# A change to a kernel

A Trainium2 kernel in Tile for eight cores. Each change is traced through the code before it is run; then its result is given, and at the end why.

## The inputs

From the reference program:

~~~python
D_MODEL = 1024
BATCH = 1
SEQ = 512
DEPTH = 1
CHUNK = 64
PLE_DIM = 256
EPS = 1e-6
D_SGU = 1024
SGU_BLOCK = 128
SGU_HEADS = 8
SGU_HEAD_DIM = D_SGU // SGU_HEADS
D_CONV = 1024
CONV_WIDTH = 31
D_POOL = 1024
POOL_WINDOWS = (2, 4, 8, 16)
POOL_GROUPS = len(POOL_WINDOWS)
POOL_GROUP_DIM = D_POOL // POOL_GROUPS
N_BRANCH = 3
D_IN = 2 * D_SGU + 2 * D_CONV + D_POOL + N_BRANCH * D_MODEL
SPLITS = (2 * D_SGU, 2 * D_SGU + 2 * D_CONV, 2 * D_SGU + 2 * D_CONV + D_POOL)
D_FF = -(-8 * D_MODEL // (3 * 256)) * 256
kernel_name = "hybrid_sgu_conformer_pool_block"
_drawn_inputs = setup_float32
def setup_float32(seed: int = 0) -> dict:
    key = jax.random.key(0)
    ks = jax.random.split(key, 32)
    f32 = jnp.float32
    def nrm(k, shape, scale):
        return jax.random.normal(k, shape, f32) * scale
    def gain(k, shape):
        return 1.0 + 0.05 * jax.random.normal(k, shape, f32)
    L = DEPTH
    return {
        "x": nrm(ks[0], (BATCH, SEQ, D_MODEL), 1.0),
        "p": nrm(ks[1], (DEPTH, BATCH, SEQ, PLE_DIM), 1.0),
        "g_mix_pre": gain(ks[2], (L, D_MODEL)),
        "w_in": nrm(ks[3], (L, D_MODEL, D_IN), D_MODEL ** -0.5),
        "w_sgu_s": nrm(ks[4], (L, SGU_HEADS, SGU_BLOCK, SGU_BLOCK), SGU_BLOCK ** -0.5),
        "b_sgu_s": 1.0 + 0.1 * jax.random.normal(ks[5], (L, SGU_HEADS, SGU_BLOCK), f32),
        "g_sgu_v": gain(ks[6], (L, D_SGU)),
        "b_sgu_v": nrm(ks[7], (L, D_SGU), 0.02),
        "w_sgu_out": nrm(ks[8], (L, D_SGU, D_MODEL), D_SGU ** -0.5),
        "w_dw": nrm(ks[9], (L, CONV_WIDTH, 1, D_CONV), CONV_WIDTH ** -0.5),
        "b_dw": nrm(ks[10], (L, D_CONV), 0.02),
        "g_conv_ln": gain(ks[11], (L, D_CONV)),
        "b_conv_ln": nrm(ks[12], (L, D_CONV), 0.02),
        "w_conv_out": nrm(ks[13], (L, D_CONV, D_MODEL), D_CONV ** -0.5),
        "w_pool": nrm(ks[14], (L, POOL_GROUPS, POOL_GROUP_DIM, POOL_GROUP_DIM), POOL_GROUP_DIM ** -0.5),
        "s_pool": 1.0 + 0.1 * jax.random.normal(ks[15], (L, D_POOL), f32),
        "w_pool_out": nrm(ks[16], (L, D_POOL, D_MODEL), D_POOL ** -0.5),
        "w_out": nrm(ks[17], (L, D_MODEL, D_MODEL), D_MODEL ** -0.5),
        "g_mix_post": gain(ks[18], (L, D_MODEL)),
        "g_ffn_pre": gain(ks[19], (L, D_MODEL)),
        "w_ffn_in": nrm(ks[20], (L, D_MODEL, 2 * D_FF), D_MODEL ** -0.5),
        "w_ffn_out": nrm(ks[21], (L, D_FF, D_MODEL), D_FF ** -0.5),
        "g_ffn_post": gain(ks[22], (L, D_MODEL)),
        "w_ple": nrm(ks[23], (L, PLE_DIM, D_MODEL), PLE_DIM ** -0.5),
        "w_ple_gate": nrm(ks[24], (L, D_MODEL, D_MODEL), D_MODEL ** -0.5),
    }
def setup_float32(seed=0):
    import zlib
    import numpy as np
    out = dict(_drawn_inputs(seed))
    spreads = {}
    factors = {'g_sgu_v': 3.367, 'b_sgu_v': 8.0, 'b_dw': 3.926, 'g_conv_ln': 2.706, 'b_conv_ln': 8.0}
    for name, (base, spread) in spreads.items():
        noise = np.random.default_rng([zlib.crc32(name.encode()), seed]).standard_normal(out[name].shape)
        drawn = base * np.exp(spread * noise) if base else spread * noise
        out[name] = __import__('jax').numpy.asarray(drawn.astype(out[name].dtype))
    for name, factor in factors.items():
        out[name] = (out[name] * factor).astype(out[name].dtype)
    return out
def setup_inputs():
    return {k: jnp.asarray(v).astype(jnp.bfloat16) for k, v in setup_float32(0).items()}
~~~

## The kernel

This version passes the check below. Parts that the changes do not touch are left out, as marked.

~~~python
import numpy as np
import ml_dtypes
from concourse import bass, mybir
BF = mybir.dt.bfloat16
F32 = mybir.dt.float32
I32 = mybir.dt.int32
A = mybir.AluOpType
AF = mybir.ActivationFunctionType
E = mybir.EngineType
X = mybir.AxisListType.X
S8 = ("core_a", "core_b", "hbm")
EPS = 1e-6
def input_shard_spec():
    return {
        "w_sgu_s": (None, S8, None, None),
        "b_sgu_s": (None, S8, None),
        "g_sgu_v": (None, S8),
        "b_sgu_v": (None, S8),
        "w_sgu_out": (None, None, ("core_a", "core_b")),
        "w_dw": (None, None, None, S8),
        "b_dw": (None, S8),
        "g_conv_ln": (None, S8),
        "b_conv_ln": (None, S8),
        "w_conv_out": (None, None, ("core_a", "core_b")),
        "w_pool": (None, ("core_a", "core_b"), None, "hbm"),
        "s_pool": (None, S8),
        "w_pool_out": (None, None, ("core_a", "core_b")),
        "w_ffn_out": (None, S8, None),
    }
def pool_tables():
    tab = np.zeros((8, 128, 3, 128), np.float32)
    j = np.arange(128)[:, None]
    i = np.arange(128)[None, :]
    for core in range(8):
        w = 2 ** (1 + core // 2)
        band = ((j <= i) & (j > i - w)).astype(np.float32)
        eye = (i == j).astype(np.float32)
        tab[core, :, 0] = band / np.minimum(i + 1, w) - eye
        tab[core, :, 1] = band / w - eye
        tab[core, :, 2] = (j - 128 > i - w).astype(np.float32) / w
    return tab
def kernel(tc, ins, outs):
    nc = tc.nc
    V, S, G, T, D = nc.vector, nc.scalar, nc.gpsimd, nc.tensor, nc.sync
    out = outs[0]
    groups = [list(range(8))]
    idx = np.arange(128)
    eye_d = nc.inline_tensor(np.eye(128, dtype=np.float32).astype(ml_dtypes.bfloat16), name="eye_d")
    m4_d = nc.inline_tensor(np.tile(np.eye(32, dtype=np.float32), (4, 1)).astype(ml_dtypes.bfloat16), name="m4_d")
    mask_d = nc.inline_tensor((idx[:, None] % 32 == idx[None, :] % 32).astype(np.float32), name="mask_d")
    sel_d = nc.inline_tensor((idx[:, None] == idx[None, :32]).astype(np.float32), name="sel_d")
    band_d = nc.inline_tensor(pool_tables().astype(ml_dtypes.bfloat16), name="band_d")
    with (
        tc.sbuf_pool(name="sb", bufs=1) as sb,
        tc.psum_pool(name="pm", bufs=6) as pm,
        tc.psum_pool(name="pt", bufs=2) as pt,
        tc.manual_schedule(engines={E.PE, E.Activation, E.DVE, E.Pool, E.SP}),
    ):
        shared = {"fs0": "win4", "fs1": "hsh", "wfo": "hnT", "fgT": "hg0", "h1T": "hg1", "fr0": "ut", "fr1": "vh", "fr2": "mx", "zg0": "mx", "zg1": "th", "z1": "zh", "fg0": "cb", "fg1": "csq",
                  "og20": "ut", "og0": "vh", "og21": "cbT", "og1": "w31", "zt": "xsq0", "zq": "xsq1", "vt": "tg", "pw": "xt2",
                  **{f"f{c}1{i}": f"f{c}0{i}" for c in "tg" for i in range(3)},
                  "bandr": "xt0", "ga": "w_conv_out", "ur": "xt3", "rB": "zh", "wple0": "xt0", "wple1": "xt1", "wpg7": "xt3",
                  **{f"wpg{i}": f"win{s}" for i, s in enumerate((2, 3, 1, 0, 5, 6, 7))}}
        def tile(shape, dt, name):
            return sb.tile(shape, dt, name=name, tag=shared.get(name, name))
        def bank(name):
            return pm.tile([128, 512], F32, name=name, tag="mm")
        def tbank(name):
            return pt.tile([128, 1024], BF, name=name, tag="tp")
        def sbank(name):
            return pt.tile([128, 512], F32, name=name, tag="tp")
        vst_all = tile([128, 8, 8], F32, "vst_all")
        cst_all = tile([128, 8, 8], F32, "cst_all")
        yc_all = tile([128, 8, 256], BF, "yc_all")
        ya_all = tile([128, 8, 256], BF, "ya_all")
        yb_all = tile([128, 8, 256], BF, "yb_all")
        mg_all = [tile([128, 8, 64], BF, f"mg_all{h}") for h in range(2)]
        hn_all = [tile([128, 8, 256], BF, f"hn_all{h}") for h in range(2)]
        f_all = [tile([128, 8, 256], BF, f"f_all{h}") for h in range(2)]
        r2_all = tile([128, 8, 32], F32, "r2_all")
        out_all = [tile([128, 8, 256], BF, f"out_all{h}") for h in range(2)]
        xt = [tile([128, 1024], BF, f"xt{t}") for t in range(4)]
        eye = tile([128, 128], BF, "eye")
        prm = tile([64, 128], BF, "prm")
        gpre = tile([8, 128], BF, "gpre")
        m4 = tile([128, 32], BF, "m4")
        xin = lambda t: ins["x"][0, t * 128:(t + 1) * 128, :]
        epsx = tile([128, 1], F32, "epsx")
        V.memset(epsx[:], EPS)
        scr = tile([128, 1], F32, "scr")
        G.memset(prm[:], 0.0)
        bcr = tile([128, 128], BF, "bcr")
        G.memset(bcr[:], 0.0)
        D.dma_start(out=xt[0][:], in_=xin(0))
        S.dma_start(out=eye[:], in_=eye_d[:, :])
        S.dma_start(out=xt[1][:], in_=xin(1))
        S.dma_start(out=gpre[:], in_=ins["g_mix_pre"][0].rearrange("(a b) -> a b", a=8))
        S.activation(scr[:], epsx[:], AF.Sqrt)
        S.dma_start(out=prm[0:31, :], in_=ins["w_dw"][0, :, 0, :])
        for r, k in ((31, "b_dw"), (32, "g_conv_ln"), (33, "b_conv_ln"), (34, "g_sgu_v"), (35, "b_sgu_v"),
# ... lines 101 to 106 left out
        def load_in(s):
            if s >= 4:
                win[s] = tile([128, 8, 256], BF, f"win{s}")
                D.dma_start(out=win[s][:], in_=w_in_v[:, :, bass.ds((pid // 2) * 256 + s * 1024, 256)])
            else:
                win[s] = tile([128, 8, 128], BF, f"win{s}")
                D.dma_start(out=win[s][:], in_=w_in_v[:, :, bass.ds(pid * 128 + s * 1024, 128)])
# ... lines 114 to 123 left out
        D.dma_start(out=bsB[:], in_=ins["b_sgu_s"][0].to_broadcast([128, 128]))
        mask = tile([128, 128], F32, "mask")
        D.dma_start(out=mask[:], in_=mask_d[:, :])
        sel = tile([128, 32], F32, "sel")
        D.dma_start(out=sel[:], in_=sel_d[:, :])
# ... lines 129 to 134 left out
        wbr, gq, big = {}, {}, {}
        xo = tile([128, 2, 256], BF, "xo")
        po = tile([32, 2, 256], BF, "po")
        FK = (128, 128, 96)
        def load(dst, src, after=None):
            d = D.dma_start(out=dst, in_=src)
            if after is not None:
                tc.add_manual_dep(d.ins, after.ins.name,
                                  mybir.DependencyInfo(mybir.DependencyClass.Sync, mybir.DependencyReason.DATA),
                                  reason="keep the queues free for the exchanges")
        def load_branch(k, after=None):
            wbr[k] = tile([128, 8, 256], BF, k)
            load(wbr[k][:], ins[k][0].rearrange("(j p) n -> p j n", p=128), after)
        def load_own(h, after=None):
            load(xo[:, h, :], ins["x"][0, bass.ds(pid * 64 + h * 32, 32), :].rearrange("t (q f) -> q t f", q=4), after)
        def load_p(h, after=None):
            load(po[:, h, :], ins["p"][0, 0, bass.ds(pid * 64 + h * 32, 32), :], after)
        g3r = tile([8, 128], BF, "g3r")
        g3T = tile([128, 8], F32, "g3T")
        def load_gain(k, after=None):
            gq[k] = tile([128, 256], BF, "q_" + k)
            load(gq[k][:], ins[k][0].rearrange("(q f) -> q f", q=4).unsqueeze(1).to_broadcast([4, 32, 256]), after)
        def load_wo(i, after=None):
            if i == 0:
                big["wo"] = tile([128, 8, 1024], BF, "wo")
            load(big["wo"][:, i * 2:(i + 1) * 2],
                 ins["w_out"][0, i * 256:(i + 1) * 256].rearrange("(j p) n -> p j n", p=128), after)
        def load_wfi(s, after=None):
            if s == 0:
                big["wfi"] = tile([128, 2, 8, 352], BF, "wfi")
            load(big["wfi"][:, s], ins["w_ffn_in"][0].rearrange("(j p) n -> p j n", p=128)
                 [:, :, bass.ds(pid * 352 + s * 2816, 352)], after)
        def load_wfo(after=None):
            big["wfo"] = tile([128, 3, 1024], BF, "wfo")
            load(big["wfo"][:, 0:2], ins["w_ffn_out"][0, 0:256].rearrange("(i p) n -> p i n", p=128), after)
            load(big["wfo"][0:96, 2], ins["w_ffn_out"][0, 256:352])
        epsq = tile([128, 4], F32, "epsq")
        for i, e in enumerate((EPS, 4 * EPS, EPS / 4, EPS)):
            V.memset(epsq[:, i:i + 1], e)
        ones = tile([128, 128], BF, "ones")
        V.memset(ones[:], 1.0)
# ... lines 176 to 188 left out
        def warm(n):
            b = sbank("warm")
            for _ in range(n):
                T.matmul(b[:, 0:128], ones[:], ones[:], start=True, stop=True)
        prmT = tile([128, 48], F32, "prmT")
        col = lambda o: prmT[:, o:o + 1]
# ... lines 195 to 198 left out
        diag = tile([128, 4, 128], BF, "diag")
        rB = tile([128, 512], BF, "rB")
        warm(20)
        def x_square(t):
            if t % 2:
                S.activation(xsq[0][:], xt[t][:], AF.Square, scale=1.0 / 32, accum_out=ssq[:, t:t + 1])
            else:
                V.scalar_tensor_tensor(xsq[1][:], xt[t][:], 1.0 / 1024, xt[t][:], A.mult, A.mult,
                                       accum_out=ssq[:, t:t + 1])
        def x_trans(xp, t):
            for i in (2, 0, 3, 1):
                for j in (2 * i, 2 * i + 1):
                    T.matmul(xp[i][:, (j % 2) * 256 + (t % 2) * 128:(j % 2) * 256 + (t % 2 + 1) * 128],
                             xt[t][:, j * 128:(j + 1) * 128], eye[:], start=True, stop=True)
        def x_evac_v(h, xp, i):
            V.tensor_tensor(hnT[:, 2 * i:2 * i + 2, h * 256:(h + 1) * 256], xp[i][:].rearrange("p (a b) -> p a b", a=2),
                            prmT[:, 40 + 2 * i:42 + 2 * i].unsqueeze(2).to_broadcast([128, 2, 256]), A.mult)
        def x_evac_s(h, xp, j):
            S.activation(hnT[:, j, h * 256:(h + 1) * 256], xp[j // 2][:, (j % 2) * 256:(j % 2 + 1) * 256], AF.Copy,
                         scale=col(40 + j))
        order = (4, 5, 0, 1, 6, 7, 2, 3)
        def proj(b, s, h, part=slice(8)):
            for j in order[part]:
                T.matmul(b, win[s][:, j, :], hnT[:, j, h * 256:(h + 1) * 256], start=j == order[0], stop=j == order[-1])
        sx = tile([128, 4], F32, "sx")
        def x_root(h):
            S.activation(sx[:, 2 * h:2 * h + 2], ssq[:, 2 * h:2 * h + 2], AF.Sqrt, bias=epsx[:, 0:1])
        def x_diag(h):
            hs = slice(2 * h, 2 * h + 2)
            V.reciprocal(rx[:, hs], sx[:, hs])
            V.tensor_tensor(diag[:, hs], eye[:].unsqueeze(1).to_broadcast([128, 2, 128]),
                            rx[:, hs].unsqueeze(2).to_broadcast([128, 2, 128]), A.mult)
        def x_spread(h):
            rb = sbank("rb")
            T.matmul(rb[:, 0:256], ones[:], diag[:, 2 * h:2 * h + 2].rearrange("p a b -> p (a b)"), start=True, stop=True)
            V.tensor_copy(rB[:, h * 256:(h + 1) * 256], rb[:, 0:256])
        x_square(0)
        xp = [bank(f"xp{i}") for i in range(4)]
# ... lines 237 to 256 left out
        x_trans(xq, 3)
        wcp = sbank("wcp")
        for g in range(4):
            T.matmul(wcp[:, g * 32:g * 32 + 31], w31[:, g].rearrange("k s c -> k (s c)"), eye[0:31, 0:31],
                     start=True, stop=True)
        for i in range(2):
            x_evac_v(1, xq, i)
# ... lines 264 to 276 left out
        x_root(1)
        S.activation(scr[:], sx[:, 3:4], AF.Gelu_apprx_tanh)
        proj(pag[1][:, 256:512], 2, 1)
        x_spread(0)
        proj(pag[0][:, 0:256], 3, 0)
        tg = tile([128, 512], F32, "tg")
        ga = tile([128, 2, 512], F32, "ga")
        def conv_scale(h):
            sl = slice(h * 256, (h + 1) * 256)
            V.tensor_tensor(ga[:, h].rearrange("p (a b) -> p a b", a=2), pag[h][:].rearrange("p (a b) -> p a b", a=2),
                            rB[:, sl].unsqueeze(1).to_broadcast([128, 2, 256]), A.mult)
        def conv_in(h):
            sl = slice(h * 256, (h + 1) * 256)
            S.activation(tg[:, sl], ga[:, h, 0:256], AF.Tanh, scale=0.5)
            V.scalar_tensor_tensor(hcp[:, 4 + h * 256:4 + (h + 1) * 256], tg[:, sl], 1.0, ga[:, h, 256:512],
                                   A.add, A.mult)
# ... lines 293 to 304 left out
        ) as cc:
            sems = list(cc.sems)
            def allgather(dst, src):
                sem = sems.pop(0)
                inc = cc.remote_dma_broadcast_einops(dst, src, remote_sem=sem, repeat="R p f -> S p R f")
                cc.wait_inc(sem, inc, acquire=[dst])
            def halves(name):
                t = tile([128, 4, 512], BF, name)
                return t, t[:, 0]
            def send_halves(dst, t, eng):
                eng(t[:, 3], t[:, 0])
                last = V.tensor_copy(t[:, 1:3], t[:, 0].unsqueeze(1).to_broadcast([128, 2, 512]))
                alltoall(dst, t[:].rearrange("p a (b f) -> p (a b) f", b=2))
                return last
            def chunk(v, h):
                return v.rearrange("p (a h k) -> p h a k", a=4, h=2)[:, h]
            def alltoall(dst, src):
                sem = sems.pop(0)
                inc = cc.remote_dma_broadcast_einops(dst, src, remote_sem=sem, rearrange="R p S f -> S p R f")
                cc.wait_inc(sem, inc, acquire=[dst])
            def newton(dst, var, n, name):
                a = tile([128, n], F32, name + "_a")
                return [
                    lambda: V.tensor_scalar(dst.bitcast(I32), var.bitcast(I32), -0.5, 0x5F3759DF, A.mult, A.add),
                    *(lambda: V.tensor_tensor(a[:], dst, dst, A.mult),
                      lambda: V.scalar_tensor_tensor(a[:], a[:], -0.5, var, A.mult, A.mult),
                      lambda: V.scalar_tensor_tensor(dst, a[:], 1.5, dst, A.add, A.mult)) * 2,
                ]
            def weave(a, b):
                for i in range(max(len(a), len(b))):
                    for steps in (a, b):
                        if i < len(steps):
                            steps[i]()
# ... lines 338 to 355 left out
            def v_proj(t):
                    i = t // 2
                    for j in range(8):
                        T.matmul(pv[i][:, (t % 2) * 128:(t % 2 + 1) * 128], hnT[:, j, t * 128:(t + 1) * 128],
                                 win[1][:, j, :], start=j == 0, stop=j == 7)
            def v_gelu(i):
                for t in (2 * i, 2 * i + 1):
                    S.activation(vt[:, t], pv[i][:, (t % 2) * 128:(t % 2 + 1) * 128], AF.Gelu_apprx_tanh,
                                 scale=rx[:, t:t + 1], accum_out=vs0[:, t:t + 1])
            def v_square():
                for t in range(4):
                    V.scalar_tensor_tensor(vsq[:], vt[:, t], 1.0, vt[:, t], A.mult, A.mult,
                                           accum_out=vs0[:, 4 + t:5 + t])
# ... lines 369 to 381 left out
            for g in range(4):
                rp = bank("rp")
                for s in range(4):
                    T.matmul(rp[s * 32:(s + 1) * 32, :], eye[:, g * 32:(g + 1) * 32], hcp[:, 4 - s:516 - s],
                             start=True, stop=True)
                (V.tensor_copy if g % 2 else S.copy)(hsh[:, g, 28:540], rp[:])
            v_proj(3)
            v_gelu(1)
            w1p = sbank("w1p")
            T.matmul(w1p[:, 0:128], ones[:], wT[:], start=True, stop=True)
            cst_s = tile([128, 128], F32, "cst_s")
            V.scalar_tensor_tensor(cst_s[:], w1p[:, 0:128], col(35), bsB[:], A.mult, A.add)
            v_square()
            i_vst = V.tensor_scalar(vst[:], vs0[:], 1.0 / 1024, None, A.mult)
# ... lines 396 to 400 left out
            load_branch("w_sgu_out")
            bandr = tile([128, 2, 4, 128], BF, "bandr")
            for t in range(4):
                for a, b in ((0, 0 if t == 0 else 1), (1, 2))[:1 if t == 3 else 2]:
                    S.mul(bandr[:, a, t], band[:, b], rx[:, t:t + 1])
            for t in (gcB, bcr):
                S.mul(t[:], t[:], 0.5)
# ... lines 408 to 412 left out
            cb = tile([128, 512], BF, "cb")
            V.tensor_scalar(cb[:], cp[:], col(31), None, A.add)
            csq = tile([128, 512], BF, "csq")
            S.activation(csq[:], cp[:], AF.Square, bias=col(31))
            zt = tile([128, 2, 512], BF, "zt")
            def z_proj(c):
                pz = bank("pz")
                for j in range(8):
                    T.matmul(pz[:], win[4][:, j, c * 128:(c + 1) * 128], hnT[:, j, :], start=j == 0, stop=j == 7)
                return pz
# ... lines 423 to 425 left out
            weave(vsteps, [])
            cstp = sbank("cstp")
            for t in range(4):
                T.matmul(cstp[:, t:t + 1], cb[:, t * 128:(t + 1) * 128], avg[:], start=True, stop=True)
                T.matmul(cstp[:, 4 + t:5 + t], csq[:, t * 128:(t + 1) * 128], avg[:], start=True, stop=True)
            cst = tile([128, 8], F32, "cst")
            i_cst = S.copy(cst[:], cstp[:, 0:8])
            allgather(cst_all[:], cst[:])
            S.copy(zt[:, 0], pz[:])
            load_branch("w_conv_out", i_cst)
            load_wo(0)
            load_wo(1)
# ... lines 438 to 446 left out
            def mix_prep():
                G.tensor_tensor(g12[:], gq["g_mix_post"][:], gq["g_ffn_pre"][:], A.mult)
                for h in range(2):
                    G.tensor_tensor(xg[:, h, :], xo[:, h, :], gq["g_ffn_pre"][:], A.mult)
            tp = tbank("tp")
            for t in range(4):
# ... lines 453 to 455 left out
            G.tensor_tensor(cbT[:].rearrange("p (a b) -> p a b", a=4), cbT[:].rearrange("p (a b) -> p a b", a=4),
                            gcB[:].unsqueeze(1).to_broadcast([128, 4, 128]), A.mult)
            ur = tile([128, 512], F32, "ur")
            ut = tile([128, 512], BF, "ut")
            def u_scale(h):
                sl = slice(h * 256, (h + 1) * 256)
                V.tensor_tensor(ur[:, sl], pu[h][:, 0:256], rB[:, sl], A.mult)
                S.activation(ut[:, sl], ur[:, sl], AF.Gelu_apprx_tanh)
            pu = [bank(f"pu{h}") for h in range(2)]
            for h in range(2):
# ... lines 466 to 468 left out
            for t in range(4):
                G.tensor_scalar(vh[:, t], vt[:, t], vrn[:, t:t + 1], vrn[:, 4 + t:5 + t], A.mult, A.add)
            weave(csteps, [])
            dgr = tile([128, 4, 128], BF, "dgr")
# ... lines 473 to 482 left out
            for t in range(4):
                T.matmul(mp[:, t * 128:(t + 1) * 128], vh[:, t], wT[:], start=True, stop=True)
            mx = tile([128, 512], BF, "mx")
            V.scalar_tensor_tensor(mx[:].rearrange("p (a b) -> p a b", a=4),
                                   mp[:].rearrange("p (a b) -> p a b", a=4), col(34),
                                   cst_s[:].unsqueeze(1).to_broadcast([128, 4, 128]), A.mult, A.add)
            ya4, ya = halves("ya4")
            V.tensor_tensor(ya, mx[:], ut[:], A.mult)
            i_ya = send_halves(ya_all[:], ya4, G.tensor_copy)
            gt = [tile([128, 512], F32, f"gt{b}") for b in range(3)]
            def gate_steps(b, h):
                pgt = bank("pgt")
                for m in range(2):
                    for j in range(8):
                        T.matmul(pgt[:, m * 128:(m + 1) * 128], win[5 + b][:, j, m * 128:(m + 1) * 128],
                                 chunk(hnO[:, j, :], h), start=j == 0, stop=j == 7)
                    yield
                S.activation(gt[b][:, h * 256:(h + 1) * 256], pgt[:, 0:256], AF.Tanh, scale=0.5)
                yield
            def gate_mm(b, h):
                g = gate_steps(b, h)
                next(g)
                next(g)
                return lambda: next(g)
            def gate(b, h):
                return gate_mm(b, h)()
            gates0 = [gate_mm(0, 0)]
# ... lines 510 to 515 left out
            for t in range(4):
                dst = lnp[t // 2][:, (t % 2) * 128:(t % 2 + 1) * 128]
                T.matmul(dst, bcr[:], ones[:], start=True, stop=False)
                T.matmul(dst, cbT[:, t * 128:(t + 1) * 128], dgr[:, t], start=False, stop=False)
                T.matmul(dst, gcB[:], dgn[:, t], start=False, stop=True)
            th = tile([128, 512], BF, "th")
            zq = tile([128, 4, 128], BF, "zq")
            yb4, yb = halves("yb4")
            for u in range(2):
                su = slice(u * 256, (u + 1) * 256)
                S.activation(th[:, su], lnp[u][:, 0:256], AF.Tanh)
                V.scalar_tensor_tensor(yb[:, su], th[:, su], 1.0, lnp[u][:, 0:256], A.add, A.mult)
            S.copy(zq[:].rearrange("p a b -> p (a b)"), pq[:])
            i_yb = send_halves(yb_all[:], yb4, G.tensor_copy)
            gates0.append(gate_mm(1, 0))
            pp = bank("pp")
            for t in range(4):
                T.matmul(pp[:, t * 128:(t + 1) * 128], zq[:, t], bandr[:, 0, t], start=True, stop=t == 0)
                if t:
                    T.matmul(pp[:, t * 128:(t + 1) * 128], zq[:, t - 1], bandr[:, 1, t - 1], start=False, stop=True)
            yc4, yc = halves("yc4")
            S.mul(yc, pp[:], col(36))
# ... lines 538 to 541 left out
            for f in gates0:
                f()
            gate(2, 0)
            mgl = []
            mgs = [tile([128, 8, 64], BF, f"mg{h}") for h in range(2)]
            for h in range(2):
                G.memset(mgs[h][:], 0.0)
            def merge(h):
# ... lines 550 to 554 left out
                def product(i, part):
                    w, y = (("w_sgu_out", ya_all), ("w_conv_out", yb_all), ("w_pool_out", yc_all))[i]
                    for r in range(8):
                        T.matmul(b[i][:, part * 128:(part + 1) * 128], wbr[w][:, r, part * 128:(part + 1) * 128],
                                 chunk(y[:, r, :], h), start=r == 0, stop=r == 7)
                def gate_sgu():
                    V.scalar_tensor_tensor(mc[:], gt[0][:, sl], 1.0, b[0][:, 0:256], A.add, A.mult)
                def gate_conv():
                    V.scalar_tensor_tensor(ma[:], gt[1][:, sl], 1.0, b[1][:, 0:256], A.add, A.mult)
                    V.tensor_tensor(ma[:], ma[:], mc[:], A.add)
                steps = [(product, 0, 0), (product, 0, 1), (product, 1, 0), (gate_sgu,), (product, 1, 1), (product, 2, 0)]
                for f, *a in steps + ([(product, 2, 1), (gate_conv,)] if h else [(gate_conv,), (product, 2, 1)]):
                    f(*a)
                    yield
                V.scalar_tensor_tensor(mc[:], gt[2][:, sl], 1.0, b[2][:, 0:256], A.add, A.mult)
                mgl.append(V.tensor_tensor(mg[:, bass.ds(own_slot, 4), :].rearrange("p a (m k) -> p m a k", m=2),
                                           ma[:].rearrange("p (m a k) -> p m a k", m=2, a=4),
                                           mc[:].rearrange("p (m a k) -> p m a k", m=2, a=4), A.add))
                alltoall(mg_all[h][:], mg[:])
                yield
            def square_sum(src, name):
                sq = tile([128, 256], BF, name + "_sq")
                ss = tile([128, 1], F32, name + "_ss")
                S.activation(sq[:], src, AF.Square, scale=1.0 / 32, accum_out=ss[:])
                return ss
            def rstd(ss, k, name, fast=True, beside=list):
                st = sbank(name + "_st")
                r = tile([128, 1], F32, name + "_r")
                if fast:
                    T.matmul(st[:, 0:1], mask[:], ss[:], start=True, stop=True)
                    S.activation(r[:], st[:, 0:1], AF.Sqrt, bias=epsq[:, k:k + 1])
                    V.reciprocal(r[:], r[:])
                else:
                    T.matmul(st[:, 0:1], mask[:], epsq[:, 2 + k:3 + k], start=True, stop=False)
                    T.matmul(st[:, 0:1], mask[:], ss[:], start=False, stop=True)
                    weave(newton(r[:], st[:, 0:1], 1, name), beside())
                return r[:, 0:1]
            def to_channels(src, name):
                tp = tbank("tp")
                for c in range(2):
                    T.transpose(tp[:, c * 128:(c + 1) * 128], src[:, c * 128:(c + 1) * 128], eye[:])
                dst = tile([128, 8, 32], BF, name)
                hsl.append(V.tensor_copy(dst[:].rearrange("p (q c) t -> p c q t", q=4),
                                         tp[:, 0:256].rearrange("p (c q t) -> p c q t", c=2, q=4)))
                return dst
            hsl, r2l = [], []
            h1 = [tile([128, 256], F32, f"h1{h}") for h in range(2)]
            def mix_out(h):
                op = bank("op")
                wo = big["wo"]
                mgm = tile([128, 4, 64], BF, f"mgm{h}")
                pairs = mg_all[h][:].rearrange("p (q t) f -> p q t f", t=2)
                V.tensor_tensor(mgm[:], pairs[:, :, 0], pairs[:, :, 1], A.add)
                for r in range(8):
                    for q in range(4):
                        T.matmul(op[q * 32:(q + 1) * 32, 0:256], mgm[:, r // 2, (r % 2) * 32:(r % 2 + 1) * 32], wo[:, r, q * 256:(q + 1) * 256],
                                 start=r == 0, stop=r == 7)
                ss = square_sum(op[:, 0:256], f"r1{h}")
                og2 = tile([128, 256], F32, f"og2{h}")
                og = tile([128, 256], F32, f"og{h}")
                def gained():
                    V.tensor_tensor(og2[:], op[:, 0:256], g12[:], A.mult)
                def gained_post():
                    V.tensor_tensor(og[:], op[:, 0:256], gq["g_mix_post"][:], A.mult)
                if h:
                    gained()
                    gained_post()
                yield
                if h == 0:
                    gained()
                r1 = rstd(ss, 1, f"r1{h}")
                hg = tile([128, 256], BF, f"hg{h}")
                def residual():
                    V.scalar_tensor_tensor(h1[h][:], og[:], r1, xo[:, h, :], A.mult, A.add)
                    return square_sum(h1[h][:], f"r2{h}")
                if h:
                    ss = residual()
                    V.scalar_tensor_tensor(og2[:], og2[:], r1, xg[:, h, :], A.mult, A.add)
                    yield
                    r2 = rstd(ss, 0, f"r2{h}")
                    S.activation(scr[:], r2, AF.Gelu_apprx_tanh)
                    V.tensor_scalar(hg[:], og2[:], r2, None, A.mult)
                else:
                    V.scalar_tensor_tensor(hg[:], og2[:], r1, xg[:, h, :], A.mult, A.add)
                yield
                hs = to_channels(hg, f"hs{h}")
                allgather(hn_all[h][:], hs[:].rearrange("p a b -> p (a b)"))
                yield
                if h:
                    return
                gained_post()
                ss = residual()
                yield
                r2 = rstd(ss, 0, f"r2{h}")
                yield
                rb = sbank(f"rb{h}")
                T.matmul(rb[:, 0:32], r2.to_broadcast([128, 128]), sel[:], start=True, stop=True)
                r2s = tile([128, 32], F32, f"r2s{h}")
                r2l.append(V.tensor_copy(r2s[:], rb[:, 0:32]))
                allgather(r2_all[:], r2s[:])
                yield
            at = [[tile([128, 256], BF, f"at{h}{i}") for i in range(3)] for h in range(2)]
            ffb = {}
            def ffn_mm(h, i, s, js=range(8)):
                n = FK[i]
                if js[0] == 0:
                    ffb[h, i, s] = bank("ffg" if s == 0 else "ffu")
                b = ffb[h, i, s]
                for j in js:
                    T.matmul(b[0:n, 0:256].rearrange("p (r t) -> p r t", r=8), big["wfi"][:, s, j, i * 128:i * 128 + n],
                             hn_all[h][:, :, j * 32:(j + 1) * 32], start=j == 0, stop=j == 7)
            fft = {}
            def ffn_gate(h, i):
                n = FK[i]
                ft = tile([128, 256], F32, f"ft{h}{i}")
                fg = tile([128, 256], F32, f"fg{h}{i}")
                fft[h, i] = ft, fg
                src = ffb[h, i, 0][0:n, 0:256]
                if h == 0:
                    fr = tile([128, 256], F32, f"fr{i}")
                    fft[h, i] = ft, fr
                    r2 = r2_all[0:n].rearrange("p r t -> p (r t)")
                    V.tensor_tensor(fg[0:n], src, r2, A.mult)
                    src = fg[0:n]
                S.activation(ft[0:n], src, AF.Tanh, scale=0.5)
                if h == 0:
                    (V if i == 2 else G).tensor_tensor(fr[0:n], fg[0:n], r2, A.mult)
            def ffn_act(h, i):
                n = FK[i]
                ft, fg = fft[h, i]
                gate = ffb[h, i, 0][0:n, 0:256] if h else fg[0:n]
                V.scalar_tensor_tensor(ft[0:n], ft[0:n], 1.0, gate, A.add, A.mult)
                V.tensor_tensor(at[h][i][0:n], ft[0:n], ffb[h, i, 1][0:n, 0:256], A.mult)
            def ffn_out(h):
                fs = tile([128, 8, 8, 32], BF, f"fs{h}")
                for m in range(0, 8, 2):
# ... lines 691 to 693 left out
                    for u in range(2):
                        dst = b[0][:, u * 256:(u + 1) * 256] if m < 6 else b[u][:, 0:256]
                        for i in range(3):
                            n = FK[i]
                            T.matmul(dst, big["wfo"][0:n, i, (m + u) * 128:(m + u + 1) * 128],
                                     at[h][i][0:n], start=i == 0, stop=i == 2)
                    if m < 6:
                        (S.copy if m else V.tensor_copy)(
                            fs[:, :, m:m + 2, :].rearrange("p s m t -> p m s t"),
                            b[0][:].rearrange("p (m s t) -> p m s t", m=2, s=8))
                    else:
                        for u in range(2):
                            S.copy(fs[:, :, m + u, :], b[u][:, 0:256].rearrange("p (s t) -> p s t", s=8))
                    if m == 6:
                        alltoall(f_all[h][:], fs[:].rearrange("p s m t -> p s (m t)"))
                    yield
            wple, wpg = [], []
            def load_wple(after):
                for k in range(2):
                    wple.append(tile([128, 1024], BF, f"wple{k}"))
                    load(wple[k][:], ins["w_ple"][0, k * 128:(k + 1) * 128], after)
            def load_wpg(js, after=None):
                for j in js:
                    wpg.append(tile([128, 1024], BF, f"wpg{j}"))
                    load(wpg[j][:], ins["w_ple_gate"][0, j * 128:(j + 1) * 128], after)
            pw = tile([128, 512], F32, "pw")
            def ple_p():
                pT = tile([128, 2, 2, 32], BF, "pT")
                tp = tbank("tp")
                for k in range(2):
                    for h in range(2):
                        T.transpose(tp[:, (k * 2 + h) * 32:(k * 2 + h + 1) * 32], po[:, h, k * 128:(k + 1) * 128],
                                    eye[0:32, 0:32])
                T.transpose(tp[:, 128:136], g3r[:], eye[0:8, 0:8])
                S.copy(pT[:].rearrange("p a b c -> p (a b c)"), tp[:, 0:128])
                S.copy(g3T[:], tp[:, 128:136])
                yield
                pwp = bank("pwp")
                for h in range(2):
                    for k in range(2):
                        for q in range(4):
                            T.matmul(pwp[q * 32:(q + 1) * 32, h * 256:(h + 1) * 256], pT[:, k, h, :],
                                     wple[k][:, q * 256:(q + 1) * 256], start=k == 0, stop=k == 1)
                yield
                S.mul(pw[:], pwp[:], 0.5)
                yield
            def tail(h):
                fp = bank("fp")
                for c in range(2):
                    for r in range(8):
                        for q in range(4):
                            m = q * 2 + c
                            T.matmul(fp[q * 32:(q + 1) * 32, c * 128:(c + 1) * 128],
                                     f_all[h][:, r, m * 32:(m + 1) * 32], eye[:], start=r == 0, stop=r == 7)
                ss = square_sum(fp[:, 0:256], f"r3{h}")
                fg = tile([128, 256], F32, f"fg{h}")
                V.tensor_tensor(fg[:], fp[:, 0:256], gq["g_ffn_post"][:], A.mult)
                yield
                r3 = rstd(ss, 1, f"r3{h}", fast=False)
                h2 = tile([128, 256], BF, f"h2{h}")
                V.scalar_tensor_tensor(h2[:], fg[:], r3, h1[h][:], A.mult, A.add)
                yield
                h2T = to_channels(h2, f"h2T{h}")
                yield
                zp = bank("zp")
                for j in range(8):
                    for q in range(4):
                        T.matmul(zp[q * 32:(q + 1) * 32, 0:256], h2T[:, j, :], wpg[j][:, q * 256:(q + 1) * 256],
                                 start=j == 0, stop=j == 7)
                zg = tile([128, 256], F32, f"zg{h}")
                S.activation(zg[:], zp[:, 0:256], AF.Tanh, scale=0.5)
                zb = tile([128, 256], BF, f"zb{h}")
                V.scalar_tensor_tensor(zb[:], zg[:], 1.0, pw[:, h * 256:(h + 1) * 256], A.add, A.mult)
                ot = tile([128, 256], BF, f"ot{h}")
                V.tensor_tensor(ot[:], zb[:], h2[:], A.add)
                allgather(out_all[h][:], ot[:])
                yield
            def tail_last(h):
                h1b = tile([128, 256], BF, "h1b")
                G.tensor_copy(h1b[:], h1[h][:])
                yield
                h1T = to_channels(h1b, "h1T")
                yield
                zh1 = bank("zh1")
                for j in range(8):
                    if j == 4:
                        yield
                    for q in range(4):
                        T.matmul(zh1[q * 32:(q + 1) * 32, 0:256], h1T[:, j, :], wpg[j][:, q * 256:(q + 1) * 256],
                                 start=j == 0, stop=j == 7)
                z1 = tile([128, 256], F32, "z1")
                S.copy(z1[:], zh1[:, 0:256])
                yield
                fT = [bank("fT0"), bank("fT1")]
                fgT = tile([128, 8, 32], BF, "fgT")
# ... lines 789 to 793 left out
                def scaled(u):
                    g3 = g3T[:, u * 4:(u + 1) * 4].unsqueeze(2).to_broadcast([128, 4, 32])
                    V.tensor_tensor(fgT[:, u * 4:(u + 1) * 4], f3[u], g3, A.mult)
                def squared(u):
                    S.activation(sqT[:, u * 4:(u + 1) * 4], f3[u], AF.Square, scale=1.0 / 32)
                scaled(0)
                squared(0)
# ... lines 801 to 805 left out
                def token_major(c):
                    for r in range(8):
                        for q in range(4):
                            m = q * 2 + c
                            T.matmul(fp[c][q * 32:(q + 1) * 32, 0:128], f_all[h][:, r, m * 32:(m + 1) * 32], eye[:],
                                     start=r == 0, stop=r == 7)
                def residual(c):
                    cs = slice(c * 128, (c + 1) * 128)
                    V.tensor_tensor(fg[:, cs], fp[c][:, 0:128], gq["g_ffn_post"][:, cs], A.mult)
                    V.scalar_tensor_tensor(h2[:, cs], fg[:, cs], r3[:, 0:1], h1[h][:, cs], A.mult, A.add)
                token_major(0)
                zp = bank("zp")
                st = sbank("r3_st")
                r3 = tile([128, 1], F32, "r3")
                for m in range(8):
                    for q in range(4):
                        T.matmul(st[q * 32:(q + 1) * 32, 0:1], sqT[:, m, :], ones[:, 0:1], start=m == 0, stop=m == 7)
                for j in range(8):
                    for q in range(4):
                        T.matmul(zp[q * 32:(q + 1) * 32, 0:256], fgT[:, j, :], wpg[j][:, q * 256:(q + 1) * 256],
                                 start=j == 0, stop=j == 7)
                S.activation(r3[:], st[:, 0:1], AF.Sqrt, bias=epsq[:, 1:2])
                V.reciprocal(r3[:], r3[:])
                S.activation(scr[:], r3[:], AF.Gelu_apprx_tanh)
                token_major(1)
                residual(0)
                zg = tile([128, 256], F32, f"zg{h}")
                V.scalar_tensor_tensor(zg[:], zp[:, 0:256], r3[:, 0:1], z1[:], A.mult, A.add)
                S.activation(zg[:], zg[:], AF.Tanh, scale=0.5)
                residual(1)
                zb = tile([128, 256], BF, f"zb{h}")
                V.scalar_tensor_tensor(zb[:], zg[:], 1.0, pw[:, h * 256:(h + 1) * 256], A.add, A.mult)
                ot = tile([128, 256], BF, f"ot{h}")
                V.tensor_tensor(ot[:], zb[:], h2[:], A.add)
                for i in range(4):
                    ps = slice(i * 32, (i + 1) * 32)
                    allgather(out_all[h][ps], ot[ps])
                yield
            def store(h):
                rows = out[0].rearrange("(r h t) f -> h t r f", r=8, h=2)[h]
                for q in range(4):
                    D.dma_start(
                        out=rows[:, :, q * 256:(q + 1) * 256], in_=out_all[h][q * 32:(q + 1) * 32])
            def run(*gens):
                for g in gens:
                    next(g, None)
            def finish(g):
                for _ in g:
                    pass
            m0, m1 = merge(0), merge(1)
            x0, x1 = mix_out(0), mix_out(1)
            o0, o1 = ffn_out(0), ffn_out(1)
            t0, t1 = tail(0), tail_last(1)
            run(m0, m0)
            g01 = gate_steps(0, 1)
            run(g01)
            finish(m0)
            finish(g01)
            gate(1, 1)
            gate(2, 1)
            S.activation(scr[:], gt[2][:, 511:512], AF.Sqrt, bias=epsx[:, 0:1], scale=0.0)
            p0 = ple_p()
            load_wfi(0, mgl[0])
            load_wple(None)
            run(m1, x0, m1, x0, m1, m1, m1, x0, m1, m1, m1, m1)
            load_wfi(1, mgl[1])
            run(p0, p0)
            finish(p0)
            load_gain("g_ffn_post")
            load_wfo()
            ffn_mm(0, 0, 0)
            run(x0, x1, x0)
            ffn_mm(0, 1, 0, range(4))
            run(x1)
            ffn_mm(0, 1, 0, range(4, 8))
            ffn_mm(0, 0, 1)
            run(x0, x1)
            ffn_mm(0, 1, 1)
            run(x1)
            ffn_gate(0, 0)
            ffn_gate(0, 1)
            ffn_mm(0, 2, 0)
            load_wpg(range(4), hsl[1])
            load_wpg(range(4, 8))
            ffn_gate(0, 2)
            ffn_act(0, 0)
            ffn_mm(0, 2, 1)
            ffn_act(0, 1)
            ffn_act(0, 2)
            ffn_mm(1, 0, 0)
            ffn_mm(1, 0, 1)
            ffn_gate(1, 0)
            finish(o0)
            ffn_act(1, 0)
            ffn_mm(1, 1, 0)
            ffn_gate(1, 1)
            ffn_mm(1, 1, 1)
            ffn_act(1, 1)
            run(t1, t1)
            ffn_mm(1, 2, 0)
            ffn_gate(1, 2)
            ffn_mm(1, 2, 1)
            ffn_act(1, 2)
            run(t0, o1, t0, o1, o1, o1, t0)
            run(t1, t0)
            S.activation(scr[:], scr[:], AF.Sqrt, bias=epsx[:, 0:1], scale=0.0)
            run(t1)
            store(0)
            finish(t1)
            store(1)
~~~

## The check

Each version is built for the chip and then run in the instruction-level simulator with its race detector on. The run must end, and the outputs must be finite and agree with the reference within bounds. A version can fail by a data race, a semaphore race, a deadlock, NaN or inf, wrong values, a read of memory that it has not written, or a refusal by the build. The simulator fills memory that was never written with NaN and refuses most reads of bytes that still belong to an earlier tile. Tile gives a tile its slot at its first write; tiles of one tag take their slots in the order in which the code first writes them, while other ready work may be reordered; a deadlock over slots is found when the kernel is built.

## Change 1, to the kernel above

~~~diff
--- before.py
+++ after.py
@@ -59,7 +59,7 @@
         shared = {"fs0": "win4", "fs1": "hsh", "wfo": "hnT", "fgT": "hg0", "h1T": "hg1", "fr0": "ut", "fr1": "vh", "fr2": "mx", "zg0": "mx", "zg1": "th", "z1": "zh", "fg0": "cb", "fg1": "csq",
                   "og20": "ut", "og0": "vh", "og21": "cbT", "og1": "w31", "zt": "xsq0", "zq": "xsq1", "vt": "tg", "pw": "xt2",
                   **{f"f{c}1{i}": f"f{c}0{i}" for c in "tg" for i in range(3)},
-                  "bandr": "xt0", "ga": "w_conv_out", "ur": "xt3", "rB": "zh", "wple0": "xt0", "wple1": "xt1", "wpg7": "xt3",
+                  "abj": "r10_sq", "abj2": "r20_sq", "bandr": "xt0", "ga": "w_conv_out", "ur": "xt3", "rB": "zh", "wple0": "xt0", "wple1": "xt1", "wpg7": "xt3",
                   **{f"wpg{i}": f"win{s}" for i, s in enumerate((2, 3, 1, 0, 5, 6, 7))}}
         def tile(shape, dt, name):
             return sb.tile(shape, dt, name=name, tag=shared.get(name, name))
@@ -599,6 +599,9 @@
                 return dst
             hsl, r2l = [], []
             h1 = [tile([128, 256], F32, f"h1{h}") for h in range(2)]
+            abc = tile([128, 3], F32, "abc")
+            abj = tile([128, 256], BF, "abj")
+            abj2 = tile([128, 256], BF, "abj2")
             def mix_out(h):
                 op = bank("op")
                 wo = big["wo"]
@@ -617,8 +620,11 @@
                 def gained_post():
                     V.tensor_tensor(og[:], op[:, 0:256], gq["g_mix_post"][:], A.mult)
                 if h:
+                    gained_post()
+                    V.scalar_tensor_tensor(abj[:], og[:], 2.0 / 1024, xo[:, h, :], A.mult, A.mult,
+                                           accum_out=abc[:, 1:2])
+                    S.activation(abj2[:], og[:], AF.Square, scale=1.0 / 32, accum_out=abc[:, 2:3])
                     gained()
-                    gained_post()
                 yield
                 if h == 0:
                     gained()
@@ -628,12 +634,20 @@
                     V.scalar_tensor_tensor(h1[h][:], og[:], r1, xo[:, h, :], A.mult, A.add)
                     return square_sum(h1[h][:], f"r2{h}")
                 if h:
-                    ss = residual()
+                    st = sbank("abc_st")
+                    T.matmul(st[:, 0:3], mask[:], abc[:], start=True, stop=True)
+                    ab = tile([128, 4], F32, "ab")
+                    V.tensor_copy(ab[:, 0:3], st[:, 0:3])
+                    V.scalar_tensor_tensor(ab[:, 3:4], ab[:, 2:3], r1, ab[:, 1:2], A.mult, A.add)
+                    V.scalar_tensor_tensor(ab[:, 3:4], ab[:, 3:4], r1, ab[:, 0:1], A.mult, A.add)
+                    V.tensor_scalar(ab[:, 3:4], ab[:, 3:4], 0.0, None, A.max)
+                    r2 = tile([128, 1], F32, f"r2{h}_r")
+                    S.activation(r2[:], ab[:, 3:4], AF.Sqrt, bias=epsq[:, 0:1])
                     V.scalar_tensor_tensor(og2[:], og2[:], r1, xg[:, h, :], A.mult, A.add)
-                    yield
-                    r2 = rstd(ss, 0, f"r2{h}")
-                    S.activation(scr[:], r2, AF.Gelu_apprx_tanh)
-                    V.tensor_scalar(hg[:], og2[:], r2, None, A.mult)
+                    V.reciprocal(r2[:], r2[:])
+                    S.activation(scr[:], r2[:], AF.Gelu_apprx_tanh)
+                    V.tensor_scalar(hg[:], og2[:], r2[:, 0:1], None, A.mult)
+                    V.scalar_tensor_tensor(h1[h][:], og[:], r1, xo[:, h, :], A.mult, A.add)
                 else:
                     V.scalar_tensor_tensor(hg[:], og2[:], r1, xg[:, h, :], A.mult, A.add)
                 yield
@@ -727,6 +741,7 @@
                 T.transpose(tp[:, 128:136], g3r[:], eye[0:8, 0:8])
                 S.copy(pT[:].rearrange("p a b c -> p (a b c)"), tp[:, 0:128])
                 S.copy(g3T[:], tp[:, 128:136])
+                S.activation(abj2[:], xo[:, 1, :], AF.Square, scale=1.0 / 32, accum_out=abc[:, 0:1])
                 yield
                 pwp = bank("pwp")
                 for h in range(2):
@@ -862,29 +877,31 @@
             finish(m0)
             finish(g01)
             gate(1, 1)
-            gate(2, 1)
-            S.activation(scr[:], gt[2][:, 511:512], AF.Sqrt, bias=epsx[:, 0:1], scale=0.0)
+            S.activation(scr[:], gt[1][:, 511:512], AF.Sqrt, bias=epsx[:, 0:1], scale=0.0)
             p0 = ple_p()
             load_wfi(0, mgl[0])
             load_wple(None)
-            run(m1, x0, m1, x0, m1, m1, m1, x0, m1, m1, m1, m1)
+            g21 = gate_steps(2, 1)
+            run(g21, x0, g21, x0, g21)
+            S.activation(scr[:], gt[2][:, 511:512], AF.Sqrt, bias=epsx[:, 0:1], scale=0.0)
+            run(m1, m1, x0, m1, m1, m1, m1, m1, m1, m1)
             load_wfi(1, mgl[1])
             run(p0, p0)
             finish(p0)
             load_gain("g_ffn_post")
             load_wfo()
             ffn_mm(0, 0, 0)
+            ffn_mm(0, 1, 0, range(4))
             run(x0, x1, x0)
-            ffn_mm(0, 1, 0, range(4))
+            ffn_mm(0, 1, 0, range(4, 8))
             run(x1)
-            ffn_mm(0, 1, 0, range(4, 8))
+            ffn_mm(0, 2, 0)
+            run(x0, x1)
             ffn_mm(0, 0, 1)
-            run(x0, x1)
+            run(x1)
             ffn_mm(0, 1, 1)
-            run(x1)
             ffn_gate(0, 0)
             ffn_gate(0, 1)
-            ffn_mm(0, 2, 0)
             load_wpg(range(4), hsl[1])
             load_wpg(range(4, 8))
             ffn_gate(0, 2)
~~~

### Trace

1. The diff, hunk by hunk.
 - `shared`: `abj` takes tag `r10_sq` and `abj2` takes tag `r20_sq`. The pool `sb` has `bufs=1`, so each tag has one slot.
 - Before `mix_out`: new `abc` [128,3] F32, and `abj`, `abj2` [128,256] BF.
 - `mix_out` step 1, h=1: `gained_post` moves first. A DVE product goes into `abj` (accum `abc[:,1:2]`) and an ACT Square into `abj2` (accum `abc[:,2:3]`).
 - `mix_out` step 2, h=1: `sbank("abc_st")`, `ab` [128,4], `r2` from a polynomial in `r1`, and `h1[1]` written last. One yield is gone.
 - `ple_p` step 1: ACT Square of `xo[:,1,:]` into `abj2` (accum `abc[:,0:1]`).
 - Driver: `gate(2,1)` becomes `g21`, woven with `x0`. The runs of `m1`, `x0`, `x1` and the `ffn_mm` calls are reordered.

2. Algebra of the new r2. `h1 = og*r1 + xo`, so its mean square is r1²·Σog²/1024 + 2·r1·Σog·xo/1024 + Σxo²/1024. The columns hold exactly those: scale 1/32 squared is 1/1024, and `2.0 / 1024` covers the cross term. `mask` has a one where the partitions agree mod 32, so the matmul adds the four quarters of each token, as in `rstd`. Horner's form is `(c2*r1 + c1)*r1 + c0`, then max 0, Sqrt with EPS, reciprocal. The values agree.

3. Who writes `abc` before the matmul reads it? Column 0 comes from `p0` step 1, run by `run(p0, p0)`. Columns 1 and 2 come from `x1` step 1. All precede `x1` step 2 in the code. `xo[:,1,:]` is loaded by `load_own`, whose call is in a part left out; `xg` in `mix_prep` also reads it. All three columns are covered.

4. Generator counts. `m1` was advanced nine times and still is: 2 + 7. The printed yields of `merge` are eight in the loop and one after `alltoall`, so `mgl[1]` exists at `load_wfi(1, mgl[1])`. `g21` has three yields and is run three times. `x1` now yields after step 1, step 2 and the allgather; its fourth advance meets `return`, which `next(g, None)` absorbs. `hsl[1]` is appended on its third advance, before `load_wpg`. The number of `sems.pop(0)` calls does not change.

5. PSUM banks, tag `mm`, 6 slots. `op` of h=0 lives from x0 step 1 to `gained_post` in step 4. Around `run(x0, x1, x0)` the live tiles are op0, ffg(0,0), ffg(0,1), then op1: four. After op1 is freed, ffg(0,2), ffu(0,0) and ffu(0,1) join the two gate banks: five. The banks of `merge` are in a left-out part. In the `tp` pool of two, `abc_st` is released by `V.tensor_copy(ab[:, 0:3], ...)`, and the preceding `st` by the Sqrt that reads it. Nothing there needs a third slot at once.

6. Tag `r10_sq`: is the `abj` share sound? `r10_sq` is written in x0 step 1 by `square_sum(op[:, 0:256], "r10")` and never touched again. `abj` is written once, in x1 step 1, later in the code. The earlier tile's only accessor is therefore behind it, and the slot is free.

7. Tag `r20_sq`: the same question for `abj2`, which is written twice. The positions of x0 follow from the driver. `run(g21, x0, g21, x0, g21)` does steps 1 and 2, and `run(m1, m1, x0, ...)` does step 3 (`to_channels`, `allgather`). Then `run(p0, p0)` executes `S.activation(abj2[:], xo[:, 1, :], ...)`: the first write of `abj2`, which takes the one slot. Next comes `run(x0, x1, x0)`:
 - x0 step 4: `gained_post()`, then `ss = residual()`, which calls `square_sum(h1[h][:], "r20")`. Its `S.activation(sq[:], ...)` is the first write of tile `r20_sq`, tag `r20_sq`.
 - x1 step 1: `S.activation(abj2[:], og[:], ...)`, the second write of `abj2`.
 - x0 step 5: `rstd` on r20.

 So the order on the Activation engine is abj2, r20_sq, abj2.

8. What does the middle write wait for? The slot is given at the first write, and with one buffer `r20_sq` needs `abj2` released. The release depends on all accessors of `abj2`, and the last accessor is the x1 Square, which stands after `r20_sq` on the same engine. `r20_sq` waits for the later `abj2` write, and that write waits for its turn behind `r20_sq`. The cycle closes within one queue; the Trainium skill's PSUM page gives ScalarE's queue as strict FIFO, so the hardware cannot pass one by the other.

9. Could the scheduler move the second `abj2` write ahead? Its data permit it: it needs `og` of h=1, which depends on `mg_all[1]` and not on r20. But `tc.manual_schedule(engines={E.PE, E.Activation, ...})` names Activation, so its order is read as the written one. If ready work on that engine were still reordered, the slot would be freed and the cycle would vanish; this is the remaining doubt.

10. Other places. `h1[1]` is written at the end of x1 step 2, before `tail_last` copies it. `r2[:, 0:1]` and `r1` are [128,1] scalars, legal on DVE. `scr` reads `gt[1][:, 511:512]`, which `gate(1, 1)` wrote just before. GpSimd gains no instruction. Nothing fails earlier than step 8.

11. Weighing: arithmetic, generator counts, visible banks and operands close. The slot cycle on tag `r20_sq` holds on any schedule that keeps Activation in written order, and is met while the kernel is built, before any value exists. The forecast is a deadlock over the slot that `abj2` and `r20_sq` share.

Verdict before the run: it deadlocks (chance of passing: 11 in 100).

### Result

The version deadlocked.

~~~text
concourse.bass_interp.DeadlockException: Deadlock detected!
Tile r20_sq_1063 (needed by I-1065, InstActivation from kernel.py::578) is waiting for a slot of tag 'r20_sq' (without tag= or offset=, a tile's tag is its name) of pool 'sb' (bufs=1); all of that tag's slots are held by abj2_768.
If the tiles on a line above must be live at the same time, raise bufs= for their tag or give some of them another tag.
Core 0, ins I-1103, InstActivation from kernel.py::578 deadlocked waiting for instruction I-1065, InstActivation from kernel.py::578 to start in instruction I-1103
Core 0, ins I-1106, InstTensorTensor from kernel.py::621 deadlocked waiting for instruction I-1103, InstActivation from kernel.py::578 to complete in instruction I-1106
Core 0, ins I-1107, InstTensorScalarPtr from kernel.py::624 deadlocked waiting for instruction I-1106, InstTensorTensor from kernel.py::621 to complete in instruction I-1107
Core 0, ins I-1108, InstActivation from kernel.py::626 deadlocked waiting for instruction I-1106, InstTensorTensor from kernel.py::621 to complete in instruction I-1108
Core 0, ins I-1108, InstActivation from kernel.py::626 deadlocked waiting for instruction I-1103, InstActivation from kernel.py::578 to start in instruction I-1108
Core 0, ins I-1109, InstTensorTensor from kernel.py::619 deadlocked waiting for instruction I-1107, InstTensorScalarPtr from kernel.py::624 to start in instruction I-1109
Core 0, ins I-1109, InstTensorTensor from kernel.py::619 deadlocked waiting for instruction I-1106, InstTensorTensor from kernel.py::621 to start in instruction I-1109
Core 0, ins I-1112, InstMatmult from kernel.py::584 deadlocked waiting for instruction I-1065, InstActivation from kernel.py::578 to complete in instruction I-1112
Core 0, ins I-1113, InstActivation from kernel.py::585 deadlocked waiting for instruction I-1112, InstMatmult from kernel.py::584 to complete in instruction I-1113
Core 0, ins I-1113, InstActivation from kernels/tile_own_c79fc4f76
~~~

## Trying a fix

Steps 7 and 8 found this fault: I-1065 is the `r20_sq` Square, `abj2_768` holds the slot, and I-1108 (line 626), its second write, queues behind I-1065 through I-1103. The repair must keep `abj2` unwritten until `r20_sq` is done; `abj` can take the `ple_p` output.

~~~diff
--- before.py
+++ after.py
@@ -742,5 +742,5 @@
                 S.copy(pT[:].rearrange("p a b c -> p (a b c)"), tp[:, 0:128])
                 S.copy(g3T[:], tp[:, 128:136])
-                S.activation(abj2[:], xo[:, 1, :], AF.Square, scale=1.0 / 32, accum_out=abc[:, 0:1])
+                S.activation(abj[:], xo[:, 1, :], AF.Square, scale=1.0 / 32, accum_out=abc[:, 0:1])
                 yield
                 pwp = bank("pwp")
~~~

`abj` is first written in `ple_p`, after the only access of `r10_sq`, and again in x1 step 1; no `r10_sq` write lies between. `abj2` is now written once, after the only access of `r20_sq`, so both tags go forward only. The added ordering is one Activation write before a DVE write of `abj`. No tile is added. The left-out banks of `merge` and the reordered driver could still hide a second slot cycle, a smaller risk. Chance of passing: 88 in 100.

The patched version passed the check.

The patched version passed the check, which confirms that no second slot cycle was hidden; it was not run on a chip. The patch cures the fault with one output name changed. Keeping `abj2` unwritten until `r20_sq` is done is one repair, not the only one: the message also offers another tag or a larger `bufs`. The DVE product into `abj` now also follows the Square in `ple_p`; every part of the change stays and no tile is added. The printed code shows no other place to mend.

## Why change 1 failed

The rule comes from Tile: with `bufs=1` a tag has one slot, given at a tile's first write and released after its last accessor, so all accesses of one tile must precede the first write of the next. Before the change `r10_sq` and `r20_sq` each had a tag that no other printed tile used, so neither waited for a slot.

On a chip. The build stops while the instructions are being ordered, so no program exists and nothing reaches a chip.

The trace in hindsight. The forecast was right. Step 7 decided it by listing the Activation order `abj2`, `r20_sq`, `abj2`; step 8 turned that into the cycle. The result settles the doubt of step 9: I-1103 waits for I-1065 to start, so the written order held and I-1108 was not moved ahead.

Step 8 does not list I-1103, the square of `op`, between the two writes. Step 9 misses that the write of `og` (I-1106) also waits for I-1103 to complete, so moving the second `abj2` write ahead alone would not have freed the slot. The recounts hold: nine advances of `m1`, three yields of `g21`, `r20_sq` in the fourth advance of `x0`. Step 6 holds too, and the patched version rests on it: `r10_sq` is finished before `ple_p` writes `abj`. Step 3 left the `load_own` call, and step 5 the banks of `merge`, to left-out lines; the pass of the patched version shows no fault there.

To carry over. When a new tile joins another tile's tag in a one-slot pool, list all accesses of both tiles, reads and writes, in driver order, across generators: no remaining access of the tile that holds the slot may wait, through an engine's fixed order or through data, for the next tile's first write.
